# A change to a kernel

A Trainium2 kernel in Tile. Each change is traced through the code before it is run; then its result is given, and at the end why.

## The inputs

From the reference program:

~~~python
D_MODEL = 1024
BATCH = 1
SEQ = 1024
DEPTH = 1
DEC_BATCH = 8
DEC_SEQ = 4
PAST_LEN = 4096
PAGE_SIZE = 128
HEAD_DIM = 128
SWA_GROUPS = ((128, 1), (512, 4), (2048, 16))
N_SWA = 3
SWA_HEADS = 4
SWA_BAND = 128
GLA_HEADS = 4
GLA_DK = 64
GLA_DV = 128
GLA_RANK = 16
GLA_TAU = 16.0
GLA_CHUNK = 64
MEM_LEN = 256
MEM_HEADS = 4
BRANCH_W = 512
N_BRANCH = 3
D_FF = 2816
ROPE_THETA = 10000.0
EPS = 1e-6
NEG = -1e30
SPLIT_SIZES = (3 * N_SWA * SWA_HEADS * HEAD_DIM,
               GLA_HEADS * GLA_DK,
               GLA_HEADS * GLA_DK,
               GLA_HEADS * GLA_DV,
               GLA_HEADS * GLA_DV,
               GLA_RANK,
               MEM_HEADS * HEAD_DIM)
SPLIT_POINTS = tuple(sum(SPLIT_SIZES[:i + 1]) for i in range(len(SPLIT_SIZES) - 1))
D_IN = sum(SPLIT_SIZES)
kernel_name = 'hybrid_dilated_gla_memory_decode_step'
~~~

The reference program's inputs, by name, type and shape:

~~~text
x_prompt: float32 [1, 1024, 1024]
x_sample: float32 [8, 4, 1024]
mem_prompt: float32 [1, 256, 1024]
cache_swa0: float32 [1, 8, 128, 2, 4, 128]
cache_swa1: float32 [1, 8, 512, 2, 4, 128]
cache_swa2: float32 [1, 8, 2048, 2, 4, 128]
cache_mem_kv: float32 [1, 8, 256, 2, 4, 128]
state_gla: float32 [1, 8, 4, 64, 128]
g_ffn1: float32 [1, 1024]
w_ffn1_in: float32 [1, 1024, 5632]
w_ffn1_out: float32 [1, 2816, 1024]
g_mix: float32 [1, 1024]
w_in: float32 [1, 1024, 6672]
w_gla_a2: float32 [1, 16, 256]
b_gla_a: float32 [1, 256]
g_gla_out: float32 [1, 128]
w_gate: float32 [1, 1024, 3072]
w_branch: float32 [1, 3, 512, 1024]
w_out: float32 [1, 1024, 1024]
g_mem: float32 [1, 1024]
w_mem_kv: float32 [1, 1024, 1024]
g_ffn2: float32 [1, 1024]
w_ffn2_in: float32 [1, 1024, 5632]
w_ffn2_out: float32 [1, 2816, 1024]
g_final: float32 [1024]
~~~

## The kernel

This version passes the check below. Parts that the changes do not touch are left out, as marked.

~~~python
import math
from collections import deque
from contextlib import ExitStack
import numpy as np
import concourse.bass as bass
import concourse.tile as tile
from concourse import mybir
from concourse.masks import make_identity
F32 = mybir.dt.float32
F32R = mybir.dt.float32r
U8 = mybir.dt.uint8
I32 = mybir.dt.int32
# ... lines 13 to 17 left out
D = 1024
KD = D // 128
# ... lines 20 to 23 left out
T = SEQ + NS
NC = 3
C = T // NC
DFF = 2816
NF = DFF // 128
E = 128
H = 4
G = 3
DK = 64
CH = 64
NB = SEQ // 128
# ... lines 35 to 38 left out
DIL = (1, 4, 16)
RES = (1, 4, 8)
COL_Q, COL_K, COL_V = 0, G * H * E, 2 * G * H * E
COL_GQ = 3 * G * H * E
COL_GK = COL_GQ + H * DK
COL_GV = COL_GK + H * DK
COL_GR = COL_GV + H * E
COL_GA = COL_GR + H * E
# ... lines 47 to 53 stand in the diff
def cs(c, nch=NC):
    return slice(c * (T // nch), (c + 1) * (T // nch))
def pieces(n):
    return ((0, 0, 128), (128, 0, 128), (n - 128, 384 - n, 128))
class Core:
    def __init__(self, tc, ctx, A, O):
        self.tc, self.nc, self.A, self.O = tc, tc.nc, A, O
        nc = self.nc
        self.cp = ctx.enter_context(tc.tile_pool(name="consts", bufs=1))
        self.wp = ctx.enter_context(tc.tile_pool(name="weights", bufs=2))
        self.tp = ctx.enter_context(tc.tile_pool(name="temps", bufs=2))
        self.sp = ctx.enter_context(tc.tile_pool(name="slabs", bufs=NSLAB))
        self.pp = ctx.enter_context(tc.tile_pool(name="psum", bufs=4, space=PSUM))
        self.dp = ctx.enter_context(tc.tile_pool(name="scratch", bufs=1, space=DRAM))
# ... lines 68 to 78 left out
        self.streams = [deque() for _ in QUOTA]
        self.later = deque()
    def tick(self):
        for q, s in zip(QUOTA, self.streams):
            for _ in range(q):
                while s:
# ... lines 85 to 89 left out
    def step(self):
        while self.later:
            try:
                next(self.later[0])
                return
            except StopIteration:
                self.later.popleft()
    def finish(self):
        while self.later:
            self.step()
    def flush(self):
        while any(self.streams):
            self.tick()
    def gains(self, names):
        nc = self.nc
        n = sum(self.A[x].shape[1] // 128 for x in names)
        rows = self.cp.tile([n, 128], F32, name="gain_rows")
        cols = self.cp.tile([128, n], F32, name="gain_cols")
        out, i = [], 0
        for x in names:
            m = self.A[x].shape[1] // 128
            nc.scalar.dma_start(rows[i:i + m], self.A[x].rearrange("o (k p) -> (o k) p", p=128))
            out.append(cols[:, i:i + m])
            i += m
        ps = self.aux()[:, :n]
        nc.tensor.transpose(ps, rows, self.ident[:n, :n])
        nc.vector.tensor_copy(cols, ps)
        return out
    def const(self, name, shape, dt=F32):
        t = self.cp.tile(list(shape), dt, name=name)
        self.nc.sync.dma_start(t, self.A[name])
        return t
    def slab(self, name, dt=F32):
        return self.sp.tile([128, T], dt, tag="s", bufs=NSLAB, name=name)
    def t352(self, name):
        return self.tp.tile([128, C], F32, tag="t352", bufs=7, name=name)
    def t264(self, name):
        return self.tp.tile([128, HC], F32, tag="t352", bufs=7, name=name)
# ... lines 128 to 131 left out
    def acc(self):
        return self.pp.tile([128, 512], F32, tag="acc", bufs=4, name="acc")
    def aux(self):
        return self.pp.tile([128, 512], F32, tag="aux", bufs=4, name="aux")
    def raw_weights(self, src, kt, cols):
        raw = self.wp.tile([128, 1024], F32, tag="raw", bufs=WBUFS[0], name="raw")
        self.nc.sync.dma_start(raw[:, :kt * cols].rearrange("p (k c) -> p k c", k=kt), src)
        return raw
    def weights(self, src, kt, cols, slabs=False, raw=None):
        nc = self.nc
        n = kt * cols
        raw = raw or self.raw_weights(src, kt, cols)
        if slabs:
            hi, lo = self.slab("swh", F32R), self.slab("swl", F32R)
        else:
            hi = self.wp.tile([128, 1024], F32R, tag="whi", bufs=WBUFS[1], name="whi")
            lo = self.wp.tile([128, 1024], F32R, tag="wlo", bufs=WBUFS[2], name="wlo")
        nc.scalar.copy(hi[:, :n], raw[:, :n])
        nc.vector.tensor_sub(lo[:, :n], raw[:, :n], hi[:, :n].bitcast(F32))
        hv = hi[:, :n].rearrange("p (k c) -> p k c", k=kt)
        lv = lo[:, :n].rearrange("p (k c) -> p k c", k=kt)
        return [hv[:, i] for i in range(kt)], [lv[:, i] for i in range(kt)]
    def product(self, ps, w, x, first=True, last=True, more=False):
        (wh, wl), (xh, xl) = w, x
        n = len(wh)
        mm = self.nc.tensor.matmul
        for k in range(n):
            mm(ps, wh[k], xh[k], start=first and k == 0, stop=False, skip_group_check=more)
            mm(ps, wh[k], xl[k], start=False, stop=False, skip_group_check=more)
            mm(ps, wl[k], xh[k], start=False, stop=last and k == n - 1, skip_group_check=more)
    def split(self, hi, lo, x, lo_eng=None):
        self.nc.scalar.copy(hi, x)
        (lo_eng or self.nc.gpsimd).tensor_sub(lo, x, hi.bitcast(F32))
# ... lines 165 to 175 left out
    def squares(self, ssq, hv, first):
        nc = self.nc
        if first:
            nc.scalar.activation(ssq, hv, AF.Square)
        else:
            sq = self.tp.tile([128, C], F32, tag="sq", bufs=2, name="sq")[:, :hv.shape[1]]
            nc.scalar.activation(sq, hv, AF.Square)
            nc.gpsimd.tensor_add(ssq, ssq, sq)
    def new_ssq(self, n=C):
        return self.tp.tile([128, C], F32, tag="ssq", bufs=2, name="ssq")[:, :n]
    def rsqrt(self, ssq):
        nc = self.nc
        n = ssq.shape[1]
        y, t = (self.small(f"rq{i}", n) for i in "yt")
        nc.vector.tensor_scalar(t, ssq, 1.0 / D, EPS, op0=ALU.mult, op1=ALU.add)
        nc.gpsimd.tensor_tensor(y, t, self.half.to_broadcast([128, n]), op=ALU.pow)
        return y
    def token_ssq(self, ssq):
        ps = self.aux()[:, :3]
        for i, (t, _, _) in enumerate(pieces(ssq.shape[1])):
            self.nc.tensor.matmul(ps[:, i:i + 1], ssq[:, t:t + 128], self.ones, start=True, stop=True)
        return ps
    def spread(self, parts):
        ps = self.aux()
        at = 0
# ... lines 201 to 206 left out
    def normed(self, h, c, r, g, x):
        nc = self.nc
        for k in range(KD):
            xn = self.t512("xn")[:, :C]
            nc.vector.scalar_tensor_tensor(xn, h[k][:, cs(c)], g[:, k:k + 1], r, op0=ALU.mult, op1=ALU.mult)
            self.split(x[0][k][:, cs(c)], x[1][k][:, cs(c)], xn, nc.vector if k % 2 else nc.gpsimd)
    def norm_steps(self, ssq, then):
        yield
        yield
        yield
        with self.tc.high_priority():
            y = self.rsqrt(self.token_ssq(ssq))
        yield
        yield
        yield
        with self.tc.high_priority():
            r = self.spread([(y[:, i:i + 1], a, b) for i, (_, a, b) in enumerate(pieces(ssq.shape[1]))])
        then(r)
    def pair(self, name, n=KD):
        hi = [self.slab(f"{name}h{i}", F32R) for i in range(n)]
        lo = [self.slab(f"{name}l{i}", F32R) for i in range(n)]
        return hi, lo
def norm_after(k, h, g, x):
    def start(c):
        ssq = k.new_ssq()
        def feature(n):
            k.squares(ssq, h[n][:, cs(c)], n == 0)
            if n == KD - 1:
                if not x:
                    x.append(k.pair("x"))
                k.later.append(k.norm_steps(ssq, lambda r: k.normed(h, c, r, g, x[0])))
        return feature
    return start
def chunk(x, c, nch=NC):
    return [v[:, cs(c, nch)] for v in x[0]], [v[:, cs(c, nch)] for v in x[1]]
class Forms:
    def __init__(self, k):
        self.k = k
        self.three = [[None] * KH, [None] * KH]
        self.last = [[None] * (KH // 2), [None] * (KH // 2)]
        self.normed = [None] * 4
        self.column = {}
    def chunk(self, c, h, r, g, in_place):
# ... lines 250 to 262 stand in the diff
                if i % 2 == 0:
                    self.last[p][i // 2] = k.slab("xs3", F32R)
                js = 5, 6
            else:
                self.three[p][i] = [k.slab("xs0", F32R)]
                js = 0, 1
            for j, kk in zip(js, (i, i + KH)):
                k.split(*self.at(p, i, j), x[kk], nc.gpsimd if kk < KH else nc.vector)
        self.normed[c] = x
    def at(self, p, i, j):
        if j == 6:
            two = self.last[p][i // 2][:, i % 2 * 2 * HC:(i % 2 + 1) * 2 * HC]
            return two[:, :HC], two[:, HC:]
        t = self.three[p][i][{0: 0, 1: 0, 4: 1, 5: 1, 2: 2, 3: 2}[j]]
        n = j % 2 * HC
        return t[:, n:n + HC], t[:, 2 * HC + n:3 * HC + n]
    def sums(self, p):
        k, nc = self.k, self.k.nc
        first, x = self.normed[2 * p:2 * p + 2]
        n = 2 * HC
        for i in range(KH):
            x11, x21, x12, x22 = first[i], first[i + KH], x[i], x[i + KH]
            a = k.slab("xt")
            t2, t1, t3, t4 = (a[:, j * HC:(j + 1) * HC] for j in range(4))
            nc.gpsimd.tensor_sub(t1, x12, x11)
            nc.gpsimd.tensor_sub(t3, x22, x12)
            nc.vector.tensor_sub(t2, x22, t1)
            nc.vector.tensor_sub(t4, x21, t2)
            self.three[p][i].append(k.slab("xs1", F32R))
            s = self.three[p][i][1:]
            k.split(s[1][:, :n], s[1][:, n:], a[:, :n], nc.vector)
            k.split(s[0][:, :n], s[0][:, n:], a[:, n:], nc.gpsimd)
            yield
        self.normed[2 * p:2 * p + 2] = None, None
    def plain(self, c):
        p, js = c // 2, (5, 6) if c % 2 else (0, 1)
        return [[self.at(p, i, j)[part] for j in js for i in range(KH)] for part in range(2)]
    def form(self, p, j):
        return [[self.at(p, i, j)[part] for i in range(KH)] for part in range(2)]
def weight_forms(k, a, b):
    nc = k.nc
    n = KH * 128
    a1, a2, b1, b2 = a[:, :n], a[:, n:2 * n], b[:, :n], b[:, n:2 * n]
    s1, s2, s3, s4 = (k.t512(f"ws{i}") for i in range(1, 5))
    nc.gpsimd.tensor_add(s1, b1, b2)
    nc.gpsimd.tensor_sub(s2, s1, a1)
    nc.gpsimd.tensor_sub(s3, a1, b1)
    nc.gpsimd.tensor_sub(s4, a2, s2)
    out = []
    for i, x in enumerate((a1, a2, s2, s1, s3, b2, s4)):
        if i in (0, 2):
            t = k.wp.tile([128, 1024], F32R, tag="whi", bufs=WBUFS[1], name="whi")
        elif i in (1, 3):
            t = k.wp.tile([128, 1024], F32R, tag="wlo", bufs=WBUFS[2], name="wlo")
        else:
            t = k.slab("swf", F32R)
        k.split(t[:, :n], t[:, n:2 * n], x, nc.vector)
        out.append([[t[:, o + j * 128:o + (j + 1) * 128] for j in range(KH)] for o in (0, n)])
    return out
def pair_products(k, w, x, done, apart=False):
    nc = k.nc
    one, three = [None, None], [None, None]
    keep = [{}, {}]
    def copy(p, name):
        t = keep[p][name] = k.t264(name)
        nc.scalar.copy(t, one[p])
    for n in range(14):
        j, p = (n % 7, n // 7) if apart else (n // 2, n % 2)
        if apart and n in (0, 7):
            while x.normed[2 * p] is not None and k.later:
                k.step()
        if j == 0:
            one[p] = k.acc()[:, :HC]
        if j == 3:
            three[p] = k.acc()[:, :HC]
        ps = k.aux()[:, :HC] if j == 1 else three[p] if j in (3, 6) else one[p]
        k.product(ps, w[j], x.form(p, j), first=j in (0, 1, 3), more=j in (2, 4, 5, 6))
        if j == 0:
            copy(p, "p1")
        elif j == 1:
            done("a1", p, ps, keep[p]["p1"])
        elif j == 2:
            copy(p, "u2")
        elif j == 4:
            copy(p, "u3")
            done("b2", p, three[p], keep[p]["u3"])
        elif j == 5:
            done("b1", p, ps, None)
# ... lines 351 to 374 stand in the diff
    for i in which:
        n = 128 if i < NB else NS
        xt = k.slab("xt")[:n, :D]
        src = k.A["x_prompt"][0, i * 128:(i + 1) * 128] if i < NB else k.A["x_sample"].rearrange("b t d -> (b t) d")
# ... lines 379 to 385 stand in the diff
    nc.gpsimd.memset(sq, 0.0)
    for i in at:
        xt, n, c = rows[i], rows[i].shape[0], i - at[0]
        half = xt[:, :512]
        nc.scalar.activation(k.t512("xjunk")[:n], half, AF.Square, accum_out=sq[:n, c:c + 1])
        half = xt[:, 512:]
        nc.vector.tensor_tensor_reduce(k.t512("xjunk")[:n], half, half, 1.0, 0.0, ALU.mult, ALU.add,
                                       sq[:n, 5 + c:6 + c])
    sq2 = k.small("xsq2", 5)
    with k.tc.high_priority():
        nc.vector.tensor_add(sq2, sq[:, 0:5], sq[:, 5:10])
        y = k.rsqrt(sq2)
    for i in at:
        x.column[i] = y[:rows[i].shape[0], i - at[0]:i - at[0] + 1]
    for at0, at1 in ((0, 4), (4, 5)) if p == 0 else ((5, 8), (8, 9)):
        for f in range(KD):
            ps = k.aux() if f % 2 else k.acc()
            w = 0
            for i in range(at0, at1):
# ... lines 405 to 415 stand in the diff
        t0, t1 = c * HC, (c + 1) * HC
# ... lines 417 to 424 stand in the diff
        k.nc.sync.dma_start(xt[i], k.A["mem_prompt"][0, i * 128:(i + 1) * 128])
    return xt
def mem_kv(k, xt, g, ktd, vd):
    nc, A = k.nc, k.A
    out = k.O["mem_kv_prompt"][0, 0]
    for _ in range(8):
        yield
    ms = k.small("mms", 4)
# ... lines 433 to 441 left out
    for _ in range(4):
# ... lines 443 to 445 left out
    for f in range(0, KD, 2):
        ps = k.aux().rearrange("p (k t) -> p k t", k=2)
        for j in range(2):
            for i in range(2):
                nc.tensor.transpose(ps[:, j, i * 128:(i + 1) * 128], xt[i][:, (f + j) * 128:(f + j + 1) * 128], k.ident)
        xn = k.t512("mxn").rearrange("p (k t) -> p k t", k=2)
        for j in range(2):
            nc.vector.tensor_scalar(xn[:, j], ps[:, j], g[:, f + j:f + j + 1], None, op0=ALU.mult)
        k.split(hi[f // 4][:, f % 4:f % 4 + 2], lo[f // 4][:, f % 4:f % 4 + 2], xn, nc.vector)
        yield
    xh = [hi[f // 4][:, f % 4] for f in range(KD)]
    xl = [lo[f // 4][:, f % 4] for f in range(KD)]
# ... lines 458 to 464 stand in the diff
        kt = k.t352("mkt")[:, :MEM]
        nc.scalar.copy(kt, ps)
        nc.sync.dma_start(ktd[h * E:(h + 1) * E], kt)
        yield
        pt = k.aux()
        for i in range(2):
            nc.tensor.transpose(pt[:, i * 128:(i + 1) * 128], kt[:, i * 128:(i + 1) * 128], k.ident)
        for i in range(2):
            nc.vector.tensor_copy(ktok[i][:, h * E:(h + 1) * E], pt[:, i * 128:(i + 1) * 128])
    for i in range(2):
# ... lines 475 to 481 stand in the diff
            k.product(pv[i], ([x[:, t] for x in xh[f:f + 2]], [x[:, t] for x in xl[f:f + 2]]), (wh, wl),
                      first=f == 0, last=f == KD - 2)
    for i in range(2):
        v = k.t512("mv")
        nc.scalar.copy(v, pv[i])
        nc.sync.dma_start(vd[i * 128:(i + 1) * 128], v)
        nc.sync.dma_start(out[i * 128:(i + 1) * 128, 1].rearrange("t h e -> t (h e)"), v)
def norm_forms_after(k, h, g, x, hd):
    def start(c):
        ssq = k.new_ssq(HC)
        def feature(n):
            hv = h[n][:, cs(c, 4)]
            with k.tc.high_priority():
# ... lines 495 to 501 stand in the diff
    nc = k.nc
    nk = len(kidx)
    sub = ([x[0][i] for i in kidx], [x[1][i] for i in kidx])
    def evac(ps, n, c):
        hv = h[n][:, cs(c, nch)]
        nc.vector.scalar_tensor_tensor(hv, ps, scale, hv, op0=ALU.mult, op1=ALU.add)
    if after_chunk is None:
        for n in range(KD):
            w = k.weights(wview[:, kidx[0]:kidx[0] + nk, n * 128:(n + 1) * 128], nk, 128)
            for c in range(NC):
                ps = k.acc()[:, :T // nch]
                k.product(ps, w, chunk(sub, c, nch))
                evac(ps, n, c)
                k.step()
        return
    ws = [k.weights(wview[:, i:i + 1, :], 1, D, slabs=j < 2) for j, i in enumerate(kidx)]
    told = deque()
    for c in range(nch):
        after = after_chunk(c)
        for n in range(KD):
            ps = k.acc()[:, :T // nch]
            col = slice(n * 128, (n + 1) * 128)
            k.product(ps, ([w[0][0][:, col] for w in ws], [w[1][0][:, col] for w in ws]), chunk(sub, c, nch))
            evac(ps, n, c)
            told.append((after, n))
            if len(told) > lag:
                f, m = told.popleft()
                f(m)
            k.step()
    for f, m in told:
        f(m)
def ffn_view(w_in, j):
    wi = w_in.rearrange("(k p) f -> p k f", p=128)
    return [wi[:, :, o + j * 128:o + (j + 1) * 128] for o in (0, DFF)]
def ffn(k, x, w_in, w_out, hd, h, after_chunk, first=None, filler=None, lag=0):
# ... lines 537 to 549 stand in the diff
                nc.sync.dma_start(hidd[j * 128:(j + 1) * 128, cs(2 * p + c, 4)], t)
            if add is not None:
                nc.vector.tensor_add(add, ps, add)
            if what[0] == "a":
                nc.scalar.activation(add, add, AF.Silu)
                silu[p][what] = add
            if what == "b2":
                second[p] = add
            elif what == "b1":
                s = silu[p]["a1"]
                nc.vector.tensor_mul(s, ps, s)
                store(s, 0)
# ... lines 562 to 580 stand in the diff
        if b < len(blocks) - 1:
            out_product(k, hid, blk, wo, h, 0.5)
        else:
            k.finish()
            out_product(k, hid, blk, wo, h, 0.5, after_chunk=after_chunk, lag=lag)
class Mix:
    def __init__(self, k, u, od, ktd, vd, g_gla):
        self.gv = g_gla
        self.k, self.nc, self.u, self.od, self.ktd, self.vd = k, k.nc, u, od, ktd, vd
        self.wi = k.A["w_in"][0].rearrange("(k p) f -> p k f", p=128)
    def proj(self, *parts):
        k = self.k
        ws = [k.weights(self.wi[:, :, col:col + n], KD, n, slabs=i > 0) for i, (col, n, _) in enumerate(parts)]
        for c in range(NC):
            for w, (col, n, evac) in zip(ws, parts):
                k.tick()
                ps = k.acc()[:n, :C]
                k.product(ps, w, chunk(self.u, c))
                evac(ps, c)
    def copy_to(self, s):
        return lambda ps, c: self.nc.scalar.copy(s[:, cs(c)], ps)
# ... lines 602 to 605 left out
    def gla_begin(self):
# ... lines 607 to 614 left out
        self.a2 = k.cp.tile([65, H * DK], F32, name="a2")
# ... lines 616 to 621 left out
        raw = k.raw_weights(self.wi[:, :, COL_GA:COL_GA + 16], KD, 16)
        rv = raw[:, :KD * 16].rearrange("p (k c) -> p k c", k=KD)
        ghl = k.wp.tile([128, 1024], F32R, tag="whi", bufs=WBUFS[1], name="whi")
        gw = ghl[:, :KD * 64].rearrange("p (k c) -> p k c", k=KD)
        nc.gpsimd.memset(ghl[:, :KD * 64].bitcast(F32), 0.0)
        nc.scalar.copy(gw[:, :, :16], rv)
        nc.vector.tensor_sub(gw[:, :, 32:48], rv, gw[:, :, :16].bitcast(F32))
        qk = [k.slab("gq"), k.slab("gk"), k.slab("gvt")]
        ws = [k.weights(self.wi[:, :, col:col + 128], KD, 128, slabs=i > 0)
              for i, col in enumerate((COL_GQ, COL_GK, COL_GV))]
        for c in range(NC):
            ps = k.acc()[:64, :C]
            x = [v for pair in zip(*chunk(self.u, c)) for v in pair]
            for i, v in enumerate(x):
                nc.tensor.matmul(ps, gw[:, i // 2], v, start=i == 0, stop=i == 2 * KD - 1)
            nc.scalar.copy(ga[:64, cs(c)], ps)
            k.step()
            for w, t in zip(ws, qk):
                ps = k.acc()[:, :C]
                k.product(ps, w, chunk(self.u, c))
                self.copy_to(t)(ps, c)
                k.step()
# ... lines 644 to 646 left out
    def log_alpha(self, dst, ps):
        nc = self.nc
        p, n = dst.shape
# ... lines 650 to 653 left out
        nc.vector.scalar_tensor_tensor(dst, ps, 0.0, t, op0=ALU.min, op1=ALU.subtract)
    def gla_proj(self, hp, qk=None):
        q, kk, *v = qk or [self.proj_copy(col + hp * 128, 128, "gqk") for col in (COL_GQ, COL_GK)]
        v += [self.proj_copy(COL_GV + (2 * hp + i) * E, E, "gvt") for i in range(len(v), 2)]
        return q, kk, v
    def gla(self, hp, q, kk, v, on):
# ... lines 660 to 675 left out
        ps = k.aux()[:NS, :128]
# ... lines 677 to 682 left out
        def decays(ps, cols, t):
# ... lines 684 to 693 left out
            nc.gpsimd.tensor_mul(ke[:, cols], kk[:, cols], ke[:, cols])
            nc.vector.tensor_mul(kd[:, cols], kk[:, cols], kd[:, cols])
# ... lines 696 to 703 left out
        ps = k.aux()[:, :NS]
        nc.tensor.matmul(ps, la_s, self.tri_s, start=True, stop=True)
# ... lines 706 to 712 left out
        def to_tokens(dst, src, quad):
            ps = k.aux()
            for j in range(4):
                i = quad * 4 + j
                nc.tensor.transpose(ps[:, j * 128:(j + 1) * 128], src[:, i * 128:(i + 1) * 128], k.ident)
            nc.scalar.copy(dst[:, quads[quad]], ps)
# ... lines 719 to 728 left out
        for c8 in range(2):
            ps2 = [k.aux(), k.aux()]
            for j in range(4):
                tt = slice((c8 * 4 + j) * 128, (c8 * 4 + j + 1) * 128)
                for half in range(2):
                    rows = slice(half * 64, half * 64 + 64)
                    for i in range(2):
                        f = slice(tt.start + i * 64, tt.start + (i + 1) * 64)
                        nc.tensor.matmul(ps2[half][i * 64:(i + 1) * 64, j * 128:(j + 1) * 128], kdt[rows, f],
                                         vt[i][rows, tt], start=True, stop=True)
# ... lines 739 to 750 left out
        def square(o):
# ... lines 752 to 756 left out
            two = k.slab("osqs", F32R)
            hi, lo = two[:, :n], two[:, 512:512 + n]
            k.split(hi, lo, sq)
# ... lines 760 to 803 left out
        ps = k.aux()[:NS, :384]
# ... lines 805 to 808 left out
        nc.scalar.copy(tok, ps)
# ... lines 810 to 813 left out
        for i in range(2):
# ... lines 815 to 820 left out
            atts.append(att)
# ... lines 822 to 835 left out
        for i in range(2):
# ... lines 837 to 842 left out
            os.append((o, square(o)))
# ... lines 844 to 846 left out
    def gla_gate(self, h, on):
        k, nc = self.k, self.nc
        def evac(ps, c):
            s = k.t352("sr")
            nc.scalar.activation(s, ps, AF.Silu)
            nc.vector.tensor_mul(on[:, cs(c)], on[:, cs(c)], s)
        self.proj((COL_GR + h * E, E, evac))
        nc.sync.dma_start(self.od[1][h * E:(h + 1) * E], on)
    def transposed(self, parts, eng):
        k, nc = self.k, self.nc
        ps = k.aux()
# ... lines 858 to 861 left out
        if eng is nc.scalar:
            nc.scalar.copy(pt[:, :n], ps[:, :n])
# ... lines 864 to 866 left out
    def mem_proj(self, h, mqd):
# ... lines 868 to 870 left out
        def sample_queries():
# ... lines 872 to 875 left out
            nc.scalar.copy(t, ps)
            nc.sync.dma_start(self.mqt[h], t)
        k.streams[3].append(sample_queries())
    def mem_head(self, h, mqd):
# ... lines 880 to 882 left out
        nc.sync.dma_start(kv[:, MEM:].rearrange("p (j e) -> p j e", j=2), self.vd.rearrange("(j p) (h e) -> p h j e", p=128, h=H)[:, h])
# ... lines 884 to 888 left out
        k.split(kvh, kvl, kv, nc.vector)
        qs = k.slab("mqs", F32R)
        def queries(t):
            q = qs[:, t % 512 * 2:t % 512 * 2 + 512]
            k.split(q[:, :256], q[:, 256:], qo[:, t:t + 256], nc.vector)
        queries(0)
        yield
        def scores(t):
# ... lines 897 to 905 left out
            p = k.t512("mp").rearrange("p (j m) -> p j m", j=2)
# ... lines 907 to 924 left out
        for i in range(5):
# ... lines 926 to 930 left out
            if pt is not None:
# ... lines 932 to 934 left out
                if i % 2 == 0:
                    half = slice((i // 2 - 1) * 512, (i // 2) * 512)
                    nc.scalar.copy(qo[:, half], po)
                    nc.sync.dma_start(self.od[2][h * E:(h + 1) * E, half], qo[:, half])
                yield
            if i < 4:
# ... lines 941 to 943 left out
                two = k.slab("mpt", F32R)
                pt = two[:, :512], two[:, 512:1024]
                k.split(*pt, ps, nc.vector)
                yield
    def mem_sample(self, h):
# ... lines 949 to 969 left out
        ps = k.aux()[:NS, :MEM]
# ... lines 971 to 976 left out
        nc.scalar.activation(p, ps, AF.Exp, bias=mx[:NS], scale=SCALE, accum_out=l[:NS])
# ... lines 978 to 986 left out
        ps = k.aux()[:, :2 * NS].rearrange("p (m r) -> p m r", m=2)
# ... lines 988 to 1004 left out
        nc.scalar.copy(row, po)
        yield
        o = k.small("mso", NS, 128, 2)
        ps = k.aux()[:, :2 * 128]
# ... lines 1009 to 1029 left out
    def rope(self, g, dst, smp):
        k, nc = self.k, self.nc
        r = RES[g]
        pv = self.permuted(dst, g)
        def evac(ps, c):
            t1, t2 = k.t352("rp1"), k.t352("rp2")
            cos, sin = self.cos[:, cs(c)], self.sin[:, cs(c)]
            nc.vector.tensor_mul(t1, ps, cos)
# ... lines 1038 to 1042 left out
            nc.gpsimd.tensor_add(pv[:, :, m0:m0 + n // r], view(t1), view(t2))
            if n < C:
                nc.gpsimd.tensor_add(smp, t1[:, n:C], t2[:, n:C])
        return evac
    def swa_unit(self, h, g):
        k, nc = self.k, self.nc
        u = (g * H + h) * E
        q, kk, v = k.slab("q"), k.slab("k"), k.slab("v")
        smp = k.tp.tile([128, 2 * NS], F32, tag="smp", bufs=8, name="smp")
        self.proj((COL_Q + u, E, self.rope(g, q, smp[:, 0:NS])))
        self.proj((COL_K + u, E, self.rope(g, kk, smp[:, NS:2 * NS])))
        self.proj((COL_V + u, E, self.copy_to(v)))
        return q, kk, v, smp
    def blocks(self, g):
# ... lines 1057 to 1061 left out
    def swa_unit_attention(self, h, g, head, q, kk, v, smp):
        k, nc = self.k, self.nc
        qp, kp = self.permuted(q, g), self.permuted(kk, g)
# ... lines 1065 to 1069 left out
        blk = self.blocks(g)
        own = self.band[:, 128:] if g < 2 else self.band2
        before = {0: 1, 1: 4, 2: 0}[g]
        P = {}
        def scores(quad):
            pq = k.slab("pq")
            for pr in range(2):
                ps = k.aux()
                two = []
                for j, (col, rr, m, prev) in enumerate(blk[quad * 4 + pr * 2:quad * 4 + pr * 2 + 2]):
# ... lines 1080 to 1084 left out
                    two.append((s, col, prev))
                for s, col, prev in two:
# ... lines 1087 to 1095 left out
        def values_to_tokens(quad):
# ... lines 1097 to 1102 left out
            nc.scalar.copy(vt[:, quad * 512:quad * 512 + 512], ps)
        def transposes(quad):
            ent = []
            for col, rr, m, prev in blk[quad * 4:quad * 4 + 4]:
                if prev:
                    ent.append((col, P[col][:, :128], col - before))
                ent.append((col, P[col][:, -128:] if prev else P[col], col))
            out = []
            for e0 in range(0, len(ent), 4):
                part = ent[e0:e0 + 4]
                pt = self.transposed([p for _, p, _ in part], nc.vector if e0 else nc.scalar)
                out += [(c, pt[i], vb) for i, (c, _, vb) in enumerate(part)]
            return out
        def values(quad, ent):
# ... lines 1117 to 1128 left out
            nc.scalar.copy(ov, pv)
        out = k.O[f"swa{g}_prompt"][0, 0]
        if g == 0:
            rows = lambda kv, i0, n: out[:, kv, h].unsqueeze(1)
            runs = [(7, 1)]
        elif g == 1:
            rows = lambda kv, i0, n: out[:, kv, h].rearrange("(m r) e -> m r e", r=4)
            runs = [(4, 4)]
        else:
            rows = lambda kv, i0, n: out[:, kv, h].rearrange("(m r) e -> m r e", r=8)[:, i0:i0 + n]
# ... lines 1139 to 1142 left out
        def keys_out(i0, n):
# ... lines 1144 to 1147 left out
            nc.scalar.copy(kt, ps[:, :n * 128])
            nc.sync.dma_start(rows(0, i0, n), kt.rearrange("p (i e) -> p i e", e=E))
# ... lines 1150 to 1163 left out
        for i0, n in runs:
            nc.sync.dma_start(rows(1, i0, n), vt3[:, i0:i0 + n])
# ... lines 1166 to 1168 left out
        ps = k.aux()[:NS, :384]
# ... lines 1170 to 1172 left out
        nc.scalar.copy(tok, ps)
# ... lines 1174 to 1180 left out
        k.streams[1].append(self.swa_sample_scores(h, g, head))
        if g == G - 1:
            k.streams[3].append(self.swa_combine(h, head))
# ... lines 1184 to 1186 left out
    def swa_sample_scores(self, h, g, head):
        k, nc = self.k, self.nc
        src = self.sqt[h * G + g]
        def load(b):
            s = k.slab("kq")[:, :2 * DT * E].rearrange("p (x t e) -> p x t e", x=2, t=DT)
            nc.sync.dma_start(s[:, 0], src[b * DT:(b + 1) * DT].partition_broadcast(128))
# ... lines 1193 to 1210 left out
        if g == G - 1:
            k.streams[3].append(self.swa_sample(h, head))
    def swa_sample(self, h, head):
# ... lines 1214 to 1230 left out
        ps = k.aux()[:, :6 * NS]
# ... lines 1232 to 1270 left out
        nc.scalar.copy(row, po)
        yield
        yield
        ps = k.aux()[:, :128]
# ... lines 1275 to 1278 left out
    def swa_combine(self, h, head):
# ... lines 1280 to 1307 left out
        for half in range(2):
# ... lines 1309 to 1311 left out
            for g in range(G):
                cb.append(k.t512("cb"))
# ... lines 1314 to 1321 left out
    def run(self):
        k = self.k
        mqd = k.dp.tile([H * E, T], F32, name="mqd")
        self.mqt = k.dp.tile([H, NS, E], F32, name="mqt")
        self.sqt = k.dp.tile([H * G, NS, E], F32, name="sqt")
        qk = self.gla_begin()
        on = []
        k.streams[0].append(self.gla(0, *self.gla_proj(0, qk), on))
# ... lines 1330 to 1333 left out
        k.streams[0].append(self.gla(1, *z, on))
# ... lines 1335 to 1339 left out
        for h in range(H):
            head = {"sc": k.tp.tile([128, G, NS], F32, tag="ssc", bufs=2, name="ssc")}
            for g in range(G):
                z = self.swa_unit(h, g)
                k.streams[0].append(self.swa_unit_attention(h, g, head, *z))
                if h == 0 and g < 2:
                    self.gla_gate(2 + g, on[2 + g])
                if g == 0:
                    k.streams[2].append(self.mem_head(h, mqd))
                    k.streams[2].append(self.mem_sample(h))
def gated_branches(k, u, od, order):
# ... lines 1351 to 1353 left out
    def load(n, some):
        raw = [k.slab("oraw") for _ in some]
        for r, kk in zip(raw, some):
            nc.sync.dma_start(r, od[n][kk * 128:(kk + 1) * 128])
        return raw
    raw = load(order[0], range(2))
    for i, n in enumerate(order):
        oh, ol = k.pair("o", H)
        raw += load(n, range(2, H))
        for kk in range(H):
            k.split(oh[kk], ol[kk], raw[kk], nc.vector if kk % 2 else nc.gpsimd)
        wb = k.A["w_branch"][0, n].rearrange("(k p) f -> p k f", p=128)
        for t in range(KD):
            if i == 0:
                out[t] = k.slab("merged")
            if t == KD - 2 and i + 1 < len(order):
                if i == 0:
                    k.flush()
                raw = load(order[i + 1], range(2))
            w1 = k.weights(wg[:, :, n * D + t * 128:n * D + (t + 1) * 128], KD, 128)
            w2 = k.weights(wb[:, :, t * 128:(t + 1) * 128], H, 128)
            def gate(c):
                k.tick()
                pg = k.acc()[:, :C]
                k.product(pg, w1, chunk(u, c))
# ... lines 1379 to 1381 left out
            ahead = [gate(c) for c in range(NC)] if t == 0 else None
            for c in range(NC):
                s = ahead[c] if ahead else gate(c)
                pb = k.acc()[:, :C]
                k.product(pb, w2, chunk((oh, ol), c))
                ov = out[t][:, cs(c)]
# ... lines 1388 to 1393 left out
def store_y(k, h, c, g_rows):
    nc = k.nc
    ps = {}
    if c == 0:
        g_rows.append(k.slab("g_rows")[:, :D])
        nc.sync.dma_start(g_rows[0], k.A["g_final"][0].partition_broadcast(128))
    def feature(f):
        half = f // 4
        if f % 4 == 0:
            for i in range(3):
                ps[half, i] = k.aux() if half == 0 or i == 0 else k.acc()
# ... lines 1405 to 1437 left out
    return feature
def build(ctx, tc, A, O, dbg=None, stop=None):
    k = Core(tc, ctx, A, O)
    nc = k.nc
    ktd = k.dp.tile([H * E, MEM], F32, name="ktd")
    vd = k.dp.tile([MEM, H * E], F32, name="vd")
    od = [k.dp.tile([H * E, T], F32, name=f"od{n}") for n in range(3)]
    hd = [k.dp.tile([D, T], F32, name=f"hd{i}") for i in range(3)]
# ... lines 1446 to 1464 stand in the diff
    ffn(k, x, A["w_ffn1_in"][0], A["w_ffn1_out"][0], hd[0], h, after, raw0,
        lambda: mem_kv(k, mem_rows(k), g_mem, ktd, vd))
    store_h(1, h)
    Mix(k, u[0], od, ktd, vd, g_gla).run()
    m = gated_branches(k, u[0], od, (1, 2, 0))
    assert not any(k.streams)
    if stop == 2:
        for n in range(3):
            nc.sync.dma_start(dbg["o"][n], od[n])
# ... lines 1474 to 1490 stand in the diff
    half = E // 2
    inv = (10000.0 ** (-np.arange(half) / half)).astype(np.float32)
    pos = np.concatenate([np.arange(SEQ), np.tile(PAST + np.arange(DT), DB)]).astype(np.float32)
    ang = (inv[:, None] * pos[None, :]).astype(np.float32).astype(np.float64)
    cos, sin = np.cos(ang).astype(np.float32), np.sin(ang).astype(np.float32)
    i = np.arange(128)
    low = np.where(i[None, :] <= i[:, None], 0.0, NEG)
# ... lines 1498 to 1502 left out
    same = b[:, None] == b[None, :]
# ... lines 1504 to 1518 left out
_INS = ["x_prompt", "x_sample", "mem_prompt", "cache_swa0", "cache_swa1", "cache_swa2", "cache_mem_kv", "state_gla",
        "g_ffn1", "w_ffn1_in", "w_ffn1_out", "g_mix", "w_in", "w_gla_a2", "b_gla_a", "g_gla_out", "w_gate", "w_branch",
        "w_out", "g_mem", "w_mem_kv", "g_ffn2", "w_ffn2_in", "w_ffn2_out", "g_final"]
_OUTS = [("y_prompt", (1, SEQ, D)), ("y_sample", (DB, DT, D)),
         ("swa0_prompt", (1, 1, 128, 2, H, E)), ("swa1_prompt", (1, 1, 512, 2, H, E)),
         ("swa2_prompt", (1, 1, 1024, 2, H, E)), ("mem_kv_prompt", (1, 1, MEM, 2, H, E)),
         ("gla_prompt", (1, 1, H, DK, E)), ("swa0_sample", (1, DB, DT, 2, H, E)),
         ("swa1_sample", (1, DB, DT, 2, H, E)), ("swa2_sample", (1, DB, DT, 2, H, E)),
         ("gla_sample", (1, DB, H, DK, E))]
# ... lines 1528 to 1532 left out
def kernel(**inputs):
    import concourse.bacc as bacc
    from concourse.bass_utils import run_bass_kernel_spmd
    arrays = host_arrays(inputs)
    nc = bacc.Bacc("TRN2", target_bir_lowering=False, num_devices=1)
    A = {n[3:]: nc.dram_tensor(n, a.shape, mybir.dt.from_np(a.dtype), kind="ExternalInput").ap()
# ... lines 1539 to 1545 left out
    return tuple(r.results[0][f"out_{n}"] for n, _ in _OUTS)
~~~

## The check

Each version is built for the chip and then run in the instruction-level simulator with its race detector on. The run must end, and the outputs must be finite and agree with the reference within bounds. A version can fail by a data race, a semaphore race, a deadlock, NaN or inf, wrong values, a read of memory that it has not written, or a refusal by the build. The simulator fills memory that was never written with NaN and refuses most reads of bytes that still belong to an earlier tile. Tile gives a tile its slot at its first write; tiles of one tag take their slots in the order in which the code first writes them, while other ready work may be reordered; a deadlock over slots is found when the kernel is built. The race detector takes semaphore waits and drains, with what follows from them, as order. Queue order serves between TensorE's matmuls and transposes, except in the row-tile case below; on another engine it does not order a compute instruction's write after an earlier compute instruction's read, whatever the distance. It also counts as data races, when nothing orders them, two engines on one PSUM bank and 32-partition quadrant, reads included; two matmuls from different row tiles of one tiling mode into one bank and quadrant; and two Pool instructions in which different Q7 cores both read or both write the same 16 partitions, the cores being counted from each operand's start partition. A wait on an engine's compute instruction covers its earlier compute instructions. Most reads of SBUF or PSUM bytes last written under another tensor's name are refused, padding included.

## Change 1, to the kernel above

~~~diff
--- before.py
+++ after.py
@@ -47,7 +47,8 @@
 COL_MQ = COL_GA + 16
 HC = T // 4
 KH = KD // 2
-HID_BLOCKS = (4, 4, 4, 4, 3, 3)
+HID_BLOCKS = (4, 3, 4, 4, 4, 3)
+HID_FIRST = 15
 NSLAB = 34
 QUOTA = (1, 1, 1, 1)
 WBUFS = (2, 2, 2)
@@ -250,13 +251,13 @@
         k, nc = self.k, self.k.nc
         p, second = c // 2, c % 2
         if in_place:
-            x = [h[kk][:, cs(c, 4)] for kk in range(KD)]
+            x = h
         else:
             two = [k.slab("xn"), k.slab("xn")]
             x = [two[kk % KH // 2][:, (kk % 2 * 2 + kk // KH) * HC:(kk % 2 * 2 + kk // KH + 1) * HC] for kk in range(KD)]
         for i in range(KH):
             for kk in (i, i + KH):
-                nc.vector.scalar_tensor_tensor(x[kk], h[kk][:, cs(c, 4)], g[:, kk:kk + 1], r,
+                nc.vector.scalar_tensor_tensor(x[kk], h[kk], g[:, kk:kk + 1], r,
                                                op0=ALU.mult, op1=ALU.mult)
             if second:
                 self.three[p][i].append(k.slab("xs2", F32R))
@@ -351,24 +352,29 @@
         elif j == 6:
             done("a2", p, ps, keep[p]["u2"])
         k.step()
-def plain_products(k, ws, x, store):
+def plain_products(k, weights, x, store):
     nc = k.nc
-    silu = {}
-    for i, c in ((0, 0), (1, 0), (0, 1), (1, 1), (0, 2), (0, 3), (1, 2), (1, 3)):
-        while x.normed[c] is None and k.later:
-            k.step()
-        ps = k.acc()[:, :HC]
-        k.product(ps, ws[i], x.plain(c))
-        if i == 0:
-            silu[c] = k.t264("silu")
-            nc.scalar.activation(silu[c], ps, AF.Silu)
-        else:
-            nc.vector.tensor_mul(silu[c], ps, silu[c])
-            store(silu[c], c)
-        if (i, c) in ((1, 1), (1, 3)):
-            k.later.append(x.sums(c // 2))
-        k.step()
-        k.step()
+    ws, silu = {}, {}
+    for p in range(2):
+        for u in range(2):
+            for c in (2 * p, 2 * p + 1):
+                while x.normed[c] is None and k.later:
+                    k.step()
+                for i in range(2):
+                    if p == 0 and c == 0:
+                        ws[u, i] = weights(u, i)
+                    ps = k.acc()[:, :HC]
+                    k.product(ps, ws[u, i], x.plain(c))
+                    if i == 0:
+                        s = k.t264("silu")
+                        nc.scalar.activation(s, ps, AF.Silu)
+                    else:
+                        nc.vector.tensor_mul(s, ps, s)
+                        store(u, s, c)
+                    k.step()
+                    if p == 0:
+                        k.step()
+        k.later.append(x.sums(p))
 def x_rows(k, which):
     nc = k.nc
     out = []
@@ -379,7 +385,7 @@
         nc.sync.dma_start(xt, src)
         out.append(xt)
     return out
-def x_features(k, rows, h, g, x, p):
+def x_features(k, rows, h, g, x, p, hd):
     nc = k.nc
     at = range(0, 5) if p == 0 else range(5, NB + 1)
     sq = k.small("xsq", 10)
@@ -405,11 +411,15 @@
                 n = rows[i].shape[0]
                 nc.tensor.transpose(ps[:, w:w + n], rows[i][:, f * 128:(f + 1) * 128], k.ident[:n, :n])
                 w += n
-            dst = h[f][:, at0 * 128:at0 * 128 + w]
-            if f % 2:
-                nc.vector.tensor_copy(dst, ps[:, :w])
-            else:
-                nc.scalar.copy(dst, ps[:, :w])
+            t0, t1 = at0 * 128, at0 * 128 + w
+            for q in range(2):
+                a, b = max(t0, 2 * q * HC), min(t1, 2 * (q + 1) * HC)
+                if a < b:
+                    dst, src = h[q][f][:, a - 2 * q * HC:b - 2 * q * HC], ps[:, a - t0:b - t0]
+                    if f % 2:
+                        nc.vector.tensor_copy(dst, src)
+                    else:
+                        nc.scalar.copy(dst, src)
             if f % 4 == 3:
                 yield
     for c in (2 * p, 2 * p + 1):
@@ -417,8 +427,10 @@
         with k.tc.high_priority():
             r = k.spread([(x.column[i], max(t0 - i * 128, 0), min(t1 - i * 128, rows[i].shape[0]))
                           for i in range(t0 // 128, (t1 - 1) // 128 + 1)])
-        x.chunk(c, h, r, g, False)
-        yield
+        x.chunk(c, [v[:, c % 2 * HC:(c % 2 + 1) * HC] for v in h[p]], r, g, False)
+        yield
+    for f in range(KD):
+        nc.sync.dma_start(hd[f * 128:(f + 1) * 128, cs(p, 2)], h[p][f])
 def mem_rows(k):
     xt = [k.slab("mem")[:, :D] for i in range(2)]
     for i in range(2):
@@ -458,7 +470,8 @@
     wv = A["w_mem_kv"][0].rearrange("(k p) c -> p k c", p=128)
     ktok = [k.slab(f"mktok{i}") for i in range(2)]
     for h in range(H):
-        w = k.weights(wv[:, :, h * E:(h + 1) * E], KD, E)
+        w = k.weights(wv[:, :, h * E:(h + 1) * E], KD, E, slabs=True)
+        yield
         yield
         ps = k.acc()[:, :MEM]
         k.product(ps, w, (xh, xl))
@@ -475,7 +488,8 @@
         nc.sync.dma_start(out[i * 128:(i + 1) * 128, 0].rearrange("t h e -> t (h e)"), ktok[i][:, :H * E])
     pv = [k.acc(), k.acc()]
     for f in range(0, KD, 2):
-        wh, wl = k.weights(wv[:, f:f + 2, H * E:], 2, H * E)
+        wh, wl = k.weights(wv[:, f:f + 2, H * E:], 2, H * E, slabs=True)
+        yield
         yield
         for i in range(2):
             t = slice(i * 128, (i + 1) * 128)
@@ -495,7 +509,7 @@
                 k.nc.sync.dma_start(hd[n * 128:(n + 1) * 128, cs(c, 4)], hv)
             k.squares(ssq, hv, n == 0)
             if n == KD - 1:
-                k.later.append(k.norm_steps(ssq, lambda r: x.chunk(c, h, r, g, True)))
+                k.later.append(k.norm_steps(ssq, lambda r: x.chunk(c, [v[:, cs(c, 4)] for v in h], r, g, True)))
         return feature
     return start
 def out_product(k, x, kidx, wview, h, scale, after_chunk=None, nch=NC, lag=0):
@@ -537,13 +551,18 @@
     nc = k.nc
     wo = w_out.rearrange("(k p) f -> p k f", p=128)
     hidd = k.dp.tile([DFF, T], F32, tag="hidd", bufs=2, name="hidd")
+    def plain_weights(u, i):
+        return k.weights(ffn_view(w_in, u)[i], KD, 128, slabs=u == (1 if first else 0),
+                         raw=first[i] if first and u == 0 else None)
+    plain_products(k, plain_weights, x,
+                   lambda u, t, c: nc.sync.dma_start(hidd[u * 128:(u + 1) * 128, cs(c, 4)], t))
     for j in range(NF):
-        raw = first if first and j == 0 else [k.raw_weights(v, KD, 128) for v in ffn_view(w_in, j)]
-        if j == 0:
-            plain_products(k, [k.weights(None, KD, 128, raw=r) for r in raw], x,
-                           lambda t, c: nc.sync.dma_start(hidd[:128, cs(c, 4)], t))
+        if j < 2:
             continue
-        w = weight_forms(k, *raw)
+        if j == 2:
+            k.step()
+            k.step()
+        w = weight_forms(k, *[k.raw_weights(v, KD, 128) for v in ffn_view(w_in, j)])
         silu, second = [{}, {}], [None, None]
         def done(what, p, ps, add):
             def store(t, c):
@@ -562,19 +581,23 @@
             elif what == "a2":
                 nc.gpsimd.tensor_mul(add, second[p], add)
                 store(add, 1)
-        pair_products(k, w, x, done, j == 1)
+        pair_products(k, w, x, done, j == 2)
     k.finish()
-    blocks = [list(range(sum(HID_BLOCKS[:i]), sum(HID_BLOCKS[:i + 1]))) for i in range(len(HID_BLOCKS))]
+    tiles = list(range(HID_FIRST, NF)) + list(range(HID_FIRST))
+    blocks = [tiles[sum(HID_BLOCKS[:i]):sum(HID_BLOCKS[:i + 1])] for i in range(len(HID_BLOCKS))]
     h += [k.slab(f"h{i}") for i in range(KD)]
     for b, blk in enumerate(blocks):
         hid = ({}, {})
         for j in blk:
             raw = k.slab("hraw")
+            if b == 0 and j == blk[0]:
+                first_raw = raw
             nc.sync.dma_start(raw, hidd[j * 128:(j + 1) * 128])
             hid[0][j], hid[1][j] = k.slab("hh", F32R), k.slab("hl", F32R)
             k.split(hid[0][j], hid[1][j], raw, nc.vector if j % 2 else nc.gpsimd)
         if b == 0:
             for i in range(KD):
+                nc.gpsimd.tensor_copy(h[i][:1, :1], first_raw[:1, :1])
                 nc.sync.dma_start(h[i], hd[i * 128:(i + 1) * 128])
         if b == 0 and filler:
             k.later.append(filler())
@@ -1446,19 +1469,16 @@
     def store_h(n, h):
         for i in range(KD):
             nc.sync.dma_start(hd[n][i * 128:(i + 1) * 128], h[i])
-    h = [k.slab(f"x{i}") for i in range(KD)]
+    two = [[k.slab("x") for _ in range(KH)] for _ in range(2)]
+    h0 = [[two[p][f // 2][:, f % 2 * 2 * HC:(f % 2 + 1) * 2 * HC] for f in range(KD)] for p in range(2)]
     rows = x_rows(k, range(5))
     raw0 = [k.raw_weights(v, KD, 128) for v in ffn_view(A["w_ffn1_in"][0], 0)]
     rows += x_rows(k, range(5, NB + 1))
     g_ffn1, g_mix, g_ffn2, g_mem, g_gla = k.gains(("g_ffn1", "g_mix", "g_ffn2", "g_mem", "g_gla_out"))
     x = Forms(k)
-    for _ in x_features(k, rows, h, g_ffn1, x, 0):
+    for _ in x_features(k, rows, h0, g_ffn1, x, 0, hd[0]):
         pass
-    def second():
-        yield from x_features(k, rows, h0, g_ffn1, x, 1)
-        store_h(0, h0)
-    h0 = h
-    k.later.append(second())
+    k.later.append(x_features(k, rows, h0, g_ffn1, x, 1, hd[0]))
     u, h = [], []
     def after(c):
         return norm_after(k, h, g_mix, u)(c)
@@ -1474,17 +1494,29 @@
         for i in range(KD):
             nc.sync.dma_start(dbg["m"][i * 128:(i + 1) * 128], m[i])
         return
-    mp = k.pair("m")
-    for c in range(NC):
+    mp = [[k.slab("mp", F32R) for i in range(KD)] for _ in range(2)]
+    n = 2 * HC
+    for p in range(2):
         for i in range(KD):
-            k.split(mp[0][i][:, cs(c)], mp[1][i][:, cs(c)], m[i][:, cs(c)])
+            k.split(mp[p][i][:, :n], mp[p][i][:, n:], m[i][:, cs(p, 2)], nc.vector if i % 2 else nc.gpsimd)
     h2 = [k.slab(f"r{i}") for i in range(KD)]
     for i in range(KD):
         nc.sync.dma_start(h2[i], hd[1][i * 128:(i + 1) * 128])
     wo = A["w_out"][0].rearrange("(k p) f -> p k f", p=128)
-    out_product(k, mp, list(range(KD - 3)), wo, h2, 1.0)
     x2 = Forms(k)
-    out_product(k, mp, [KD - 3, KD - 2, KD - 1], wo, h2, 1.0, after_chunk=norm_forms_after(k, h2, g_ffn2, x2, hd[2]), nch=4)
+    norm = norm_forms_after(k, h2, g_ffn2, x2, hd[2])
+    for p in range(2):
+        after = [norm(2 * p + c) for c in range(2)]
+        for f in range(KD):
+            w = k.weights(wo[:, :, f * 128:(f + 1) * 128], KD, 128)
+            for c in range(2):
+                ps = k.acc()[:, :HC]
+                k.product(ps, w, ([v[:, c * HC:(c + 1) * HC] for v in mp[p]],
+                                  [v[:, n + c * HC:n + (c + 1) * HC] for v in mp[p]]))
+                hv = h2[f][:, cs(2 * p + c, 4)]
+                nc.vector.tensor_add(hv, ps, hv)
+                after[c](f)
+                k.step()
     g_rows, h3 = [], []
     ffn(k, x2, A["w_ffn2_in"][0], A["w_ffn2_out"][0], hd[2], h3, lambda c: store_y(k, h3, c, g_rows), lag=2)
 def shape_constants():
~~~

### Trace

1. The diff, hunk by hunk.
   - Constants: `HID_BLOCKS` is reordered (sum still 22); `HID_FIRST = 15` is new.
   - `Forms.chunk`: `h` now arrives already cut to a chunk.
   - `plain_products`: hidden tiles 0 and 1 (u), weights built on demand, `sums(p)` queued after each half.
   - `x_features`: writes two half-token views per feature (tag "s"), stores to `hd` itself.
   - `mem_kv`: weights move from whi/wlo to slabs, with one more yield.
   - `norm_forms_after`: passes views.
   - `ffn`: plain weights for two tiles, two steps at j == 2, rotated blocks, a one-element Pool copy into `h[i]`.
   - `build`: 8 slabs "x" as halves; `mp` packs hi and lo per token half; `w_out` becomes one pass over p, f, c, with `ssq` made two at a time.

2. Sizes: T = 1056, HC = 264, so a half is 2·HC = 528 and a slab holds two halves. In `x_features`, p = 0, tokens 0..512 go to q = 0. For 512..640, q = 0 takes 512..528 (ps 0..16) and q = 1 takes 528..640 (dst 0..112, ps 16..128). For p = 1, 640..1024 lands at 112..496 and 1024..1056 at 496..528. Every column of both halves is written, `h[0]` wholly in p = 0 and `h[1]` by the end of p = 1's transposes. Both `x.chunk` and `hd[..., cs(p, 2)]` come after those writes.

3. Does chunk 2 read row tile 4's norm? `x.column[4]` is set in p = 0 and read in p = 1, as in the old `second()`; the interval gains no other `rsqrt`. Operand shapes into `scalar_tensor_tensor` remain [128, 264].

4. Slabs in the first FFN (34). Rows 9 and x 8 give 17. After p = 0: rows 4, `two[1]` 4, xn 4, xs 10 make 22. `x_features` p = 1 takes seven steps: four feature yields, two chunks, the store. Tile u = 0 gives 4 products with 2 steps each, so it ends within u = 0. Peak at chunk 3: x 4 + xn 8 + xs 20 = 32. The store frees 4, then the u = 1 weights take 4: 32 again.

5. `sums(0)` runs in half p = 1 with the u = 1 weights alive. Trip i = 0: 32 + xt + xs1 = 34. Trip i = 1: 33 + xt = 34, and xs1 would be the 35th. However, the last readers of the xn slabs holding kk 0, 1, 4, 5 are among the four `tensor_sub` calls, and these stand before the split that first writes xs1. Two slots return, so the count is 33. Trips 2 and 3 are lower.

6. Does `sums` overwrite data still needed? It rewrites xs2 (j = 5), which `plain(1)` reads. `k.later.append(x.sums(p))` now follows both u of that half, so the products read first and Tile orders the write after them. At j == 2 two steps advance `sums(1)` to i = 1; swf 3 brings 28 to 31, and trip i = 2 reaches 33. With `apart`, p = 1 forms start at n = 7 behind `while x.normed[2 * p] is not None`. From j = 3 on, 28 + 3 + 3 = 34 at most.

7. Do whi/wlo hold the plain weights too long? First FFN: u = 0 uses two whi and two wlo until p = 1's u = 0 products; u = 1 uses slabs. `mem_kv` starts later, and `weight_forms` comes after. The raw tag needs two: `raw0` is consumed before u = 1 loads. Room suffices in program order.

8. Blocks: 15..18, 19..21, 0..3, 4..7, 8..11, 12..14. Each is contiguous, as `wview[:, kidx[0]:kidx[0] + nk]` requires, and 22 tiles are covered once. The last has 3, as before, so `slabs=j < 2` and the 16-slab pair still total 8 + 6 + 4 + 16 = 34.

9. `nc.gpsimd.tensor_copy(h[i][:1, :1], first_raw[:1, :1])`: `first_raw` was written by a DMA of the full tile; both operands are SBUF and start at partition 0, so only Q7 core 0 works. The DMA into `h[i]` overwrites that element, and Tile tracks write after write. `hd[0]` is written in both halves long before.

10. `mem_kv` slabs: 1024 columns fit 1056. About h 8 + block 8 + raw 1 + mem 2 + normalised memory (its allocation is left out) + ktok 2 + weights 2, well under 34 by the printed part. `pv` holds two acc banks across yields; the blocks use one at a time out of four.

11. Final projection. `mp[p][i]` has hi in 0..528 and lo in 528..1056; the views `c * HC` and `n + c * HC` match. Eight k terms cover all of `w_out`, so the old scale 1.0 sum equals `tensor_add(hv, ps, hv)`, with one PSUM input. m 8 + mp 16 = 24, then h2 reuses what m leaves.

12. `ssq` has `bufs=2`. Half p = 0 makes ssq0 and ssq1. Their reader `token_ssq` runs on the fourth step of each `norm_steps`. By the end of p = 0 only two steps have run, yet p = 1, f = 0, c = 0 first writes ssq2. Is this a slot cycle? In code order ssq2 must wait for `token_ssq(ssq0)` two steps on, and ssq3 (f = 0, c = 1) for `token_ssq(ssq1)` at step 10, in f = 3.

13. What those matmuls need: ssq0 and ssq1, complete in p = 0; aux tiles, which no product here takes; `rsqrt(0)` and `spread(0)`, which read neither ssq2 nor ssq3. The products of p = 1 need acc, released by `tensor_add`. The "sq" tiles may both wait on ssq3's adds, but `token_ssq` uses no "sq". So the blocked activations have no path back to the matmuls: other ready work runs first and the slot comes free. No cycle.

14. Second FFN: `first` is None, so u = 0 uses slabs. h2 8 + xs 20 + weights 4 = 32. `sums(0)` trip 0: 34. Trip 1: 33 + xt + xs1 = 35 in code order, and h2 cannot return since p = 1 needs it. Does xs1 wait for ever? `ws[0, 0]` is last read by the product at c = 3, i = 0, which reads xs of p = 1 and an acc bank, nothing from `sums(0)`. That product may go first and frees two slabs. Trip 2 then starts from 8 + 20 + 2 + 2 = 32. It also closes without a cycle.

15. `sums(1)`: 24 + 8 = 32 at the start; h2[0] and h2[4] free at trip 0's last subtraction. After two steps: 26 + 4 + swf 3 = 33, xt 34, then two return. Norms for chunks 2 and 3 finish within 11 of p = 0's 16 steps, before `sums(0)` is queued.

16. Weighing: indices, values and writers agree. Races are excluded by Tile's ordering on tracked tiles. The riskiest new access is the first write of ssq2 and ssq3 with two slots still held, closed by `token_ssq` depending only on p = 0 data, with the 35th slab of step 14 next. Both need the scheduler to take later ready work, which the stated rule allows. The forecast is a pass, with a slot deadlock as the main residual.

Verdict before the run: it passes the check (chance of passing: 77 in 100).

### Result

The version passed the check. It also gave the right result on a Trainium2 chip.

## Why change 1 passed

A near version deadlocked:

~~~text
DeadlockException: Deadlock detected!
Tile xt_23213 (needed by I-23214, InstTensorTensor from kernel.py::288) is waiting for a slot of tag 's' of pool 'slabs' (bufs=34); all of that tag's slots are held by r1_21427, r2_21428, r3_21429, r5_21431, r6_21432, r7_21433, swf_23189, swf_23192, swf_23195, xs0_22148, xs0_22155, xs0_22162, xs0_22169, xs0_22684, xs0_22691, xs0_22698, xs0_22705, xs1_22931, xs1_22968, xs1_23005, xs1_23042, xs1_23160, xs2_22386, xs2_22394, xs2_22401, xs2_22409, xs2_22817, xs2_22825, xs2_22832, xs2_22840, xs3_22387, xs3_22402, xs3_22818, xs3_22833.
[cut]
~~~

From that version to this one:

~~~diff
--- before.py
+++ after.py
@@ -561,4 +561,5 @@
             continue
         if j == 2:
+            k.step()
             k.step()
         w = weight_forms(k, *[k.raw_weights(v, KD, 128) for v in ffn_view(w_in, j)])
~~~

The change could most easily have broken in the second FFN, where the normed values are views of `h2`. When `x.sums(1)` starts, tag 's' holds 8 `h2` slabs, 20 xs0/xs2/xs3 and 4 xs1: 32 of 34. Each trip needs two slots (xt, xs1). It gives back xt at its end and, before xs1 is first written, two `h2` slabs, whose last readers are among its four `tensor_sub` calls; `tensor_sub(t4, x21, t2)` is the last of these in code order.

The two `k.step()` calls at `if j == 2:` run two trips before `weight_forms` takes three swf slabs. That leaves 30, then 33 with swf. Trip 2's xt makes 34, and r2 and r6 come back.

The near version has one step: 31 after trip 0, 34 with swf. Its message shows this: r1, r2, r3, r5, r6, r7 (r0 and r4 gone), 3 swf, 8 xs0, 5 xs1, 8 xs2, 4 xs3, and xt refused. The cycle, traced in code, is this: r1 and r5 wait for trip 1, and trip 1 needs xt. The swf slabs wait for the `p = 1` products, which need the forms that `sums(1)` makes.

The rule is from the code and message: 34 slots, each freed only after its tile's last use. The first FFN has four slots more room when `x.sums(1)` starts: 28 are held there, against 32.

The trace in hindsight. One sentence is false: step 5 says that trips 2 and 3 are lower. After trip 1 the count is 32 with the u = 1 weights alive, so trip 2's xt and xs1 make 34 again; that leaves 33, and trip 3's xt makes 34 before two xn slabs return. Both still fit, so the forecast is not affected. Step 15 decided it: 32 at the start, 33 after two trips and swf, xt the 34th. The near run's list confirms its account of r0 and r4. It did not ask what one step would give, and step 16 ranked the ssq slots first and step 14's 35th slab next; the pass closes both as build deadlocks. Step 6's 31 and 33 for the first FFN recount correctly. Step 10's total rests partly on left-out lines, as it says.

To carry over. When queued generator steps both take and free slots of a shared tag, count the slots at the point where long-lived tiles of that tag are first written, for each caller separately. Check that the remaining steps still have the slots that they take before they give any back.
